# A change to a kernel

A Trainium2 kernel in Tile for eight cores. Each change is traced through the code before it is run; then its result is given, and at the end why.

## The inputs

From the reference program:

~~~python
D_MODEL = 1024
BATCH = 1
SEQ = 256
DEPTH = 1
HEAD_DIM = 64
N_HEADS_MOBA = 8
N_HEADS_RWKV = 8
W_MOBA = N_HEADS_MOBA * HEAD_DIM
W_RWKV = N_HEADS_RWKV * HEAD_DIM
MOBA_BLOCK = 256
MOBA_TOPK = 3
Q_CHUNK = 32
NUM_BUCKETS = 32
MAX_DISTANCE = 1024
D_FF = 2816
DECAY_LORA = 64
AAA_LORA = 64
GATE_LORA = 160
RMS_EPS = 1e-6
GN_EPS = HEAD_DIM * 1e-5
IN_COLS = 3 * W_MOBA + 3 * W_RWKV + 2 * D_MODEL
kernel_name = "hybrid_moba_rwkv7_macaron"
_drawn_inputs = setup_float32
def setup_float32(seed: int = 0) -> dict:
    key = jax.random.key(0)
    ks = iter(jax.random.split(key, 48))
    L, D = DEPTH, D_MODEL
    nrm = lambda shape, s: s * jax.random.normal(next(ks), shape, jnp.float32)
    uni = lambda shape, lo, hi: jax.random.uniform(next(ks), shape, jnp.float32, lo, hi)
    return {
        "x": jax.random.normal(next(ks), (BATCH, SEQ, D), jnp.float32),
        "rel_bias": nrm((NUM_BUCKETS, N_HEADS_MOBA), 0.1),
        "norm_ffn1": 1.0 + nrm((L, D), 0.05),
        "ffn1_gate": _dense(next(ks), (L, D, D_FF), D),
        "ffn1_up": _dense(next(ks), (L, D, D_FF), D),
        "ffn1_down": _dense(next(ks), (L, D_FF, D), D_FF),
        "norm_mix": 1.0 + nrm((L, D), 0.05),
        "w_in": _dense(next(ks), (L, D, IN_COLS), D),
        "mix_rkv": uni((L, 3, W_RWKV), 0.0, 1.0),
        "mix_wag": uni((L, 3, D), 0.0, 1.0),
        "w_lora_a": _dense(next(ks), (L, D, DECAY_LORA), D),
        "w_lora_b": _dense(next(ks), (L, DECAY_LORA, W_RWKV), DECAY_LORA, 0.1),
        "w0": uni((L, W_RWKV), -6.5, -1.5),
        "a_lora_a": _dense(next(ks), (L, D, AAA_LORA), D),
        "a_lora_b": _dense(next(ks), (L, AAA_LORA, W_RWKV), AAA_LORA, 0.1),
        "a0": nrm((L, W_RWKV), 0.1),
        "g_lora_a": _dense(next(ks), (L, D, GATE_LORA), D),
        "g_lora_b": _dense(next(ks), (L, GATE_LORA, W_RWKV), GATE_LORA),
        "k_k": 0.85 + nrm((L, W_RWKV), 0.05),
        "k_a": 1.0 + nrm((L, W_RWKV), 0.05),
        "r_k": nrm((L, N_HEADS_RWKV, HEAD_DIM), 0.1),
        "ln_x_w": 1.0 + nrm((L, W_RWKV), 0.05),
        "ln_x_b": nrm((L, W_RWKV), 0.02),
        "proj_a": _dense(next(ks), (L, W_MOBA, D), W_MOBA),
        "proj_b": _dense(next(ks), (L, W_RWKV, D), W_RWKV),
        "w_out": _dense(next(ks), (L, D, D), D),
        "norm_ffn2": 1.0 + nrm((L, D), 0.05),
        "ffn2_gate": _dense(next(ks), (L, D, D_FF), D),
        "ffn2_up": _dense(next(ks), (L, D, D_FF), D),
        "ffn2_down": _dense(next(ks), (L, D_FF, D), D_FF),
        "norm_final": 1.0 + nrm((D,), 0.05),
    }
def setup_float32(seed=0):
    import zlib
    import numpy as np
    out = dict(_drawn_inputs(seed))
    spreads = {}
    factors = {'rel_bias': 6.669,
     'w_lora_a': 8.0,
     'w_lora_b': 8.0,
     'a_lora_a': 4.762,
     'a_lora_b': 4.783,
     'a0': 4.563,
     'k_k': 5.559,
     'k_a': 3.994,
     'ln_x_w': 4.118,
     'ln_x_b': 8.0,
     'norm_ffn2': 2.935}
    for name, (base, spread) in spreads.items():
        noise = np.random.default_rng([zlib.crc32(name.encode()), seed]).standard_normal(out[name].shape)
        drawn = base * np.exp(spread * noise) if base else spread * noise
        out[name] = __import__('jax').numpy.asarray(drawn.astype(out[name].dtype))
    for name, factor in factors.items():
        out[name] = (out[name] * factor).astype(out[name].dtype)
    return out
def setup_inputs():
    return {k: jnp.asarray(v).astype(jnp.bfloat16) for k, v in setup_float32(0).items()}
~~~

## The kernel

This version passes the check below.

~~~python
import math
import numpy as np
import ml_dtypes
import concourse.bass as bass
import concourse.tile as tile
from concourse import mybir
C8 = ("core_a", "core_b", "hbm")
def input_shard_spec():
    return {
        "rel_bias": (None, C8),
        "ffn1_gate": (None, None, C8),
        "ffn1_up": (None, None, C8),
        "ffn1_down": (None, None, C8),
        "ffn2_gate": (None, None, C8),
        "ffn2_up": (None, None, C8),
        "ffn2_down": (None, None, C8),
        "mix_rkv": (None, None, C8),
        "w_lora_a": (None, C8, None),
        "a_lora_a": (None, C8, None),
        "w_lora_b": (None, None, C8),
        "a_lora_b": (None, None, C8),
        "g_lora_b": (None, None, C8),
        "w0": (None, C8),
        "a0": (None, C8),
        "k_k": (None, C8),
        "k_a": (None, C8),
        "ln_x_w": (None, C8),
        "ln_x_b": (None, C8),
        "r_k": (None, C8, None),
        "proj_a": (None, None, C8),
        "proj_b": (None, None, C8),
        "w_out": (None, None, C8),
        "norm_final": (C8,),
        "norm_mix": (None, C8),
        "norm_ffn2": (None, C8),
    }
BF = mybir.dt.bfloat16
F32 = mybir.dt.float32
OP = mybir.AluOpType
ACTF = mybir.ActivationFunctionType
KAP = 0.5 * math.exp(-0.5)
NEG = -1e30
def _bucket(d):
    if d < 16:
        return d
    starts = [16, 21, 27, 35, 46, 59, 77, 99, 128, 166, 216]
    b = 15
    for s in starts:
        if d >= s:
            b += 1
    return b
def _consts():
    i = np.arange(128)
    eye = (i[:, None] == i[None, :]).astype(np.float32)
    cols = {}
    mats = []
    off = 0
    def add(name, m):
        nonlocal off
        full = np.zeros((128, m.shape[1]), np.float32)
        full[: m.shape[0]] = m
        cols[name] = (off, m.shape[1])
        off += m.shape[1]
        mats.append(full)
    add("eye", eye)
    add("two", 2.0 * eye)
    bd = eye.copy()
    bd[:64, :64] -= 1.0 / 64
    bd = bd[:, :64].copy()
    bd2 = np.zeros((128, 128), np.float32)
    bd2[:64, :64] = bd[:64]
    bd2[64:, 64:] = bd[:64]
    add("cent", bd2)
    blk = np.zeros((128, 128), np.float32)
    blk[:64, :64] = 1.0 / 64
    blk[64:, 64:] = 1.0 / 64
    add("mean64", blk)
    bc = np.zeros((128, 2), np.float32)
    bc[:64, 0] = 1.0
    bc[64:, 1] = 1.0
    add("bcol", bc)
    s, t = i[:, None], i[None, :]
    add("us", (t > s).astype(np.float32))
    add("ui", (t >= s).astype(np.float32))
    add("um1", ((t // 2 == s // 2) & (t > s)).astype(np.float32))
    tt, ss = i[:, None], i[None, :]
    for m in (2, 4, 8, 16, 32, 64):
        add(f"lm{m}", ((tt // (2 * m) == ss // (2 * m)) & (tt // m % 2 == 1) & (ss // m % 2 == 0)).astype(np.float32))
    arr = np.concatenate(mats, 1).astype(ml_dtypes.bfloat16)
    oh = np.zeros((33, 384), np.float32)
    for j in range(383):
        d = 255 - j
        oh[32 if d < 0 else _bucket(d), j] = 1.0
    return arr, cols, oh.astype(ml_dtypes.bfloat16)
def kernel(tc, ins, outs):
    nc = tc.nc
    V, A, PE, SP, PL = nc.vector, nc.scalar, nc.tensor, nc.sync, nc.gpsimd
    carr, cc_, oh = _consts()
    cdram = nc.inline_tensor(carr, name="c_all")
    ohdram = nc.inline_tensor(oh, name="c_oh")
    NC = carr.shape[1]
    CE = 256
    CM = cc_["lm4"][0]
    Wd = ins
    with tc.sbuf_pool(name="sb", bufs=1) as pool, tc.psum_pool(name="ps", bufs=1) as pp, \
            tc.tile_pool(name="dr", bufs=1, space=bass.MemoryType.DRAM) as dp, tc.manual_schedule():
        def sb(name, shape, dt=BF):
            return pool.tile(shape, dt, name=name)
        def ps(tag, name, shape, dt=F32):
            return pp.tile(shape, dt, tag=f"b{tag}", name=name)
        def mm(out, l, r, start, stop):
            PE.matmul(out, lhsT=l, rhs=r, start=start, stop=stop, skip_group_check=True)
        def lnexp():
            A.preload_act_table_set("natural_log_exp_and_others")
        MS = [(0, 128), (128, 128), (256, 96)]
        rA = [sb(f"rA{m}", [w, 8, 256]) for m, (o, w) in enumerate(MS)]
        rB = [sb(f"rB{m}", [w, 8, 256]) for m, (o, w) in enumerate(MS)]
        recv2t = sb("recv2", [128, 8, 288])
        recv2 = recv2t[:, :, 32:288]
        recg = sb("recg", [128, 8, 64])
        lwa = sb("lwa", [128, 8, 128])
        recv3 = sb("recv3", [128, 8, 128])
        recv8 = sb("recv8", [128, 8, 128])
        recv4 = sb("recv4", [128, 8, 256])
        recv5 = sb("recv5", [128, 8, 256])
        recs2 = sb("recs2", [128, 8, 2])
        recs5 = sb("recs5", [128, 8, 2])
        R7 = [sb(f"recv7{h}", [128, 8, 129]) for h in range(2)]
        HV = [slice(0, 128), slice(128, 256)]
        slots = {}
        for h in range(2):
            for m in range(3):
                slots["A", h, m] = rA[m][:, :, HV[h]]
                slots["B", h, m] = rB[m][:, :, HV[h]]
            slots["2", h] = recv2[:, :, HV[h]]
            slots["4", h] = recv4[:, :, HV[h]]
            slots["5", h] = recv5[:, :, HV[h]]
            slots["7", h] = R7[h][:]
        slots["3"], slots["8"], slots["s2"], slots["s5"], slots["g"], slots["L"] = recv3[:], recv8[:], recs2[:], recs5[:], recg[:], lwa[:]
        names = list(slots)
        cm = tc.collective(replica_groups=[list(range(8))], shared_outs=[r[:] for r in rA + rB + [recv2t, recg, lwa, recv3, recv8, recv4, recv5, recs2, recs5] + R7], sems=len(names))
        cc = cm.__enter__()
        xt = sb("xt", [128, 2, 1024])
        row1 = sb("row1", [8, 128])
        cst = sb("cst", [128, NC])
        SP.dma_start(out=xt[:, 0, :], in_=Wd["x"][0, 0:128, :])
        A.dma_start(out=cst[:, 0:CE], in_=cdram[:, 0:CE])
        SP.dma_start(out=row1[:], in_=Wd["norm_ffn1"][0, :].rearrange("(f p) -> f p", p=128))
        SP.dma_start(out=xt[:, 1, :], in_=Wd["x"][0, 128:256, :])
        lnexp()
        def cn(name, rows=128):
            o, w = cc_[name]
            return cst[0:rows, o:o + w]
        g1w = sb("g1", [128, 8, 352])
        u1w = sb("u1", [128, 8, 352])
        for k in (slice(0, 4), slice(4, 8)):
            SP.dma_start(out=g1w[:, k, :], in_=Wd["ffn1_gate"][0, :, :].rearrange("(k p) c -> p k c", p=128)[:, k, :])
        for k in (slice(0, 4), slice(4, 8)):
            SP.dma_start(out=u1w[:, k, :], in_=Wd["ffn1_up"][0, :, :].rearrange("(k p) c -> p k c", p=128)[:, k, :])
        def hcols(m):
            return bass.DynSlice(m, 128, step=2) if m < 2 else slice(256, 352)
        def load_down(tag, d, gate=None):
            v = d[0, :, :].rearrange("(r c) f -> c r f", r=8)
            t01 = sb(f"d{tag}01", [128, 8, 256])
            t2 = sb(f"d{tag}2", [96, 8, 128])
            if gate is not None:
                for t in (t01, t2):
                    V.tensor_copy(t[0:1, 0, 0:1], gate)
            SP.dma_start(out=t01[:], in_=d[0, :, :].rearrange("(r c) f -> r c f", r=8)[:, 0:256, :].rearrange("r (j m) f -> j r (m f)", m=2))
            SP.dma_start(out=t2[:], in_=v[256:352, :, :])
            return [t01[:, :, 0:128], t01[:, :, 128:256], t2[:]]
        lws = sb("lws", [128, 128])
        lg = sb("lg", [128, 8, 160])
        SP.dma_start(out=lws[:, 0:64], in_=Wd["w_lora_a"][0, :, :])
        SP.dma_start(out=lws[:, 64:128], in_=Wd["a_lora_a"][0, :, :])
        pid = nc.sync.partition_id()
        d1w = load_down("1", Wd["ffn1_down"])
        ppid = PE.partition_id()
        rmt = sb("rm", [128, 288], F32)
        rm = rmt[:, 32:288]
        tgx = sb("tgx", [128, 64])
        rows = sb("rows", [27, 128])
        srow = sb("srow", [10, 64])
        rb = sb("rb", [33, 1])
        ohs = sb("ohs", [33, 384])
        ones = sb("ones", [128, 128], F32)
        onecol = sb("onecol", [128, 1])
        onesb = sb("onesb", [128, 128])
        V.memset(onesb[:], 1.0)
        eps = sb("eps", [128, 2], F32)
        zer = sb("zer", [128, 256])
        V.memset(zer[:], 0.0)
        V.memset(rb[:], NEG)
        V.memset(ones[:], 1.0)
        V.memset(onecol[:], 1.0)
        V.memset(eps[:, 0:1], 1e-6)
        V.memset(eps[:, 1:2], 64e-5)
        PL.dma_start(out=rows[3:27, :], in_=Wd["mix_wag"][0, :, :].rearrange("a (f p) -> (a f) p", p=128))
        for i, n in enumerate(("norm_mix", "norm_ffn2")):
            PL.dma_start(out=rows[i:i + 1, :], in_=Wd[n][:, :])
        PL.dma_start(out=rows[2:3, :], in_=Wd["norm_final"].rearrange("(o p) -> o p", o=1))
        for i, n in enumerate(("w0", "a0", "k_k", "k_a")):
            PL.dma_start(out=srow[i:i + 1, :], in_=Wd[n][:, :])
        for i, n in enumerate(("ln_x_w", "ln_x_b")):
            SP.dma_start(out=srow[4 + i:5 + i, :], in_=Wd[n][:, :])
        SP.dma_start(out=srow[6:7, :], in_=Wd["r_k"][0, :, :])
        SP.dma_start(out=srow[7:10, :], in_=Wd["mix_rkv"][0, :, :])
        SP.dma_start(out=rb[0:32, :], in_=Wd["rel_bias"][:, :])
        SP.dma_start(out=ohs[:], in_=ohdram[:, :])
        win = Wd["w_in"][0, :, :].rearrange("(k p) c -> p k c", p=128)
        lb = sb("lb", [128, 64])
        w6 = sb("w6", [128, 8, 384])
        lgb1 = sb("lgb1", [128, 64])
        lgb2 = sb("lgb2", [32, 64])
        wgab = sb("wgab", [128, 8, 256])
        pa2 = sb("pa2", [128, 8, 128])
        pb2 = sb("pb2", [128, 8, 128])
        wo = sb("wo", [128, 8, 128])
        g2w = sb("g2", [128, 8, 352])
        u2w = sb("u2", [128, 8, 352])
        W6OFF = (2048, 1536, 2560, 512, 1024, 0)
        def load_w6(i):
            SP.dma_start(out=w6[:, :, 64 * i:64 * i + 64], in_=win[:, :, bass.ds(pid * 64 + W6OFF[i], 64)])
        incs = {}
        def gather(key, src):
            incs[key] = cc.remote_dma_broadcast_einops(slots[key], src, remote_sem=cc.sems[names.index(key)], repeat="R p f -> S p R f")
        def wait(key):
            cc.wait_inc(cc.sems[names.index(key)], incs[key], acquire=[slots[key]])
        wcount = [0]
        def warm(bank, dep, n):
            wcount[0] += 1
            pw_ = ps(bank, f"warm{wcount[0]}", [128, 256])
            for _ in range(n):
                mm(pw_[0:128, :], dep[:, 0:128], dep, True, True)
        warm(3, zer[:], 8)
        psv = ps(2, "psv", [128, 16], BF)
        PE.transpose(psv[:, 0:8], row1[:], cn("eye")[0:8, 0:8])
        V1 = sb("V1", [128, 8], F32)
        junk = sb("junk", [128, 1024])
        ssq = sb("ssq", [128, 2], F32)
        V.tensor_copy(V1[:], psv[:, 0:8])
        hT = sb("hT", [128, 8, 256])
        lnt = sb("lnt", [128, 2], F32)
        rs1 = sb("rs1", [128, 2], F32)
        dg = sb("dg", [128, 2, 128])
        for i in range(2):
            A.activation(junk[:], xt[:, i, :], ACTF.Square, accum_out=ssq[:, i:i + 1])
        A.activation(lnt[:], ssq[:], ACTF.Ln, scale=1.0 / 1024, bias=eps[:, 0:1])
        A.activation(rs1[:], lnt[:], ACTF.Exp, scale=-0.5)
        A.preload_act_table_set("silu_and_others")
        for i in range(2):
            for f4 in range(2):
                pt = ps(4 + 2 * i + f4, f"pt{i}{f4}", [128, 4, 128])
                for j in range(4):
                    f = 4 * f4 + j
                    PE.matmul(pt[:, j, :], lhsT=xt[:, i, 128 * f:128 * f + 128], rhs=cn("eye"), start=True, stop=True)
                if i == 1 and f4 == 1:
                    for t in range(2):
                        V.tensor_scalar(dg[:, t, :], cn("eye"), rs1[:, t:t + 1], None, OP.mult)
                V.tensor_tensor(hT[:, 4 * f4:4 * f4 + 4, 128 * i:128 * i + 128], pt[:], V1[:, 4 * f4:4 * f4 + 4].unsqueeze(2).to_broadcast([128, 4, 128]), OP.mult)
        rn1 = sb("rn1", [128, 256], F32)
        def ffn_bank(tag, h, m):
            return ps(3 * h + m, f"gu{tag}{h}{m}", [128, 2, 128])
        def ffn_mm(p, h, m, j, src, wgt, ks=range(8)):
            o, w = MS[m]
            for k in ks:
                mm(p[0:w, j, :], wgt[:, k, hcols(m)], src[:, k, HV[h]], j == 0 and k == 0, k == 7)
        def ffn_us(tag, h, m, p, rstd):
            o, w = MS[m]
            us = sb(f"us{tag}{h}{m}", [128, 2, 128])
            sv = sb(f"sv{tag}{h}{m}", [128, 128])
            V.tensor_tensor(us[0:w, :, :], p[0:w, :, :], rstd[0:w, HV[h]].unsqueeze(1).to_broadcast([w, 2, 128]), OP.mult)
            A.activation(sv[0:w, :], us[0:w, 0, :], ACTF.Silu)
            return tag, h, m, us, sv
        def ffn_hd(t):
            tag, h, m, us, sv = t
            o, w = MS[m]
            hd = sb(f"hid{tag}{h}{m}", [w, 128])
            V.tensor_tensor(hd[:], us[0:w, 1, :], sv[0:w, :], OP.mult)
            gather((tag, h, m), hd[:])
            return hd
        def down(tag, h, rr, dw, pd, start):
            for m in range(3):
                wait((tag, h, m))
                for r in range(8):
                    mm(pd[:], dw[m][:, r, :], rr[m][:, r, HV[h]], start and m == 0 and r == 0, m == 2 and r == 7)
        gu = {}
        for h in range(2):
            for m in range(3):
                gu[h, m] = ffn_bank("A", h, m)
        for ks in (range(4), range(4, 8)):
            for m in range(3):
                ffn_mm(gu[0, m], 0, m, 0, hT, g1w, ks)
        prx = ps(6, "prx", [128, 256])
        for i in range(2):
            PE.matmul(prx[:, 128 * i:128 * i + 128], lhsT=onesb[:], rhs=dg[:, i, :], start=True, stop=True)
        V.tensor_copy(rn1[:], prx[:])
        for m in range(2):
            ffn_mm(gu[1, m], 1, m, 0, hT, g1w)
        us = {}
        for m in range(2):
            ffn_mm(gu[0, m], 0, m, 1, hT, u1w, range(4))
        def up(h, m):
            ffn_mm(gu[h, m], h, m, 1, hT, u1w, range(4, 8) if h == 0 and m < 2 else range(8))
            us[h, m] = ffn_us("A", h, m, gu[h, m], rn1)
        up(0, 0)
        up(0, 1)
        ffn_hd(us[0, 0])
        up(0, 2)
        ffn_hd(us[0, 1])
        up(1, 0)
        ffn_hd(us[0, 2])
        up(1, 1)
        ffn_hd(us[1, 0])
        ffn_hd(us[1, 1])
        pv2 = ps(0, "pv2", [128, 32], BF)
        ffn_mm(gu[1, 2], 1, 2, 0, hT, g1w)
        up(1, 2)
        hd = ffn_hd(us[1, 2])
        PE.transpose(pv2[:, 0:27], rows[:], cn("eye")[0:27, 0:27])
        gather("L", lws[:])
        lnexp()
        VB = sb("VB", [128, 27], F32)
        V.tensor_copy(VB[:], pv2[:, 0:27])
        pss = ps(1, "pss", [128, 16])
        for h in range(2):
            PE.matmul(pss[64 * h:64 * h + 64, 0:10], lhsT=srow[:], rhs=cn("eye")[0:10, 0:10], start=True, stop=True)
        VS = sb("VS", [128, 16], F32)
        V.tensor_copy(VS[:, 0:10], pss[:, 0:10])
        rbw = sb("rbw", [33, 128])
        V.tensor_copy(rbw[:], rb[:].to_broadcast([33, 128]))
        px = [ps(6 + h, f"px1{h}", [128, 128]) for h in range(2)]
        for h in range(2):
            mm(px[h][:], xt[:, h, bass.ds(ppid * 128, 128)], cn("two"), True, False)
        pv = ps(2, "pv", [128, 384])
        m1b = sb("m1b", [128, 24])
        m2b = sb("m2b", [128, 24])
        m1 = sb("m1", [128, 24], F32)
        V.tensor_scalar(m1[:], VB[:, 3:27], -1.0, 1.0, OP.mult, OP.add)
        V.tensor_copy(m2b[:], VB[:, 3:27])
        V.tensor_copy(m1b[:], m1[:])
        lw2 = sb("lw2", [128, 8, 128])
        def fold_wa(eng, dst, mv, a, k0=0, k1=8):
            eng.tensor_tensor(dst[:, k0:k1, 64 * a:64 * a + 64], lwa[:, k0:k1, 64 * a:64 * a + 64], mv[:, 8 * a + k0:8 * a + k1].unsqueeze(2).to_broadcast([128, k1 - k0, 64]), OP.mult)
        VH = sb("VH", [128, 3], F32)
        V.tensor_scalar(VH[:, 2:3], VB[:, 1:2], 0.5, None, OP.mult)
        V.tensor_scalar(VS[:, 10:13], VS[:, 7:10], -1.0, 1.0, OP.mult, OP.add)
        V.tensor_scalar(VS[:, 13:14], VS[:, 3:4], 0.5, None, OP.mult)
        V.tensor_scalar(VS[:, 14:15], VS[:, 3:4], -0.5, 1.0, OP.mult, OP.add)
        V.tensor_scalar(VH[:, 0:2], VS[:, 0:2], 0.5, None, OP.mult)
        rk_b = sb("rk_b", [128, 128])
        V.memset(recv2t[:, :, 0:32], 0.0)
        V.memset(rmt[:, 0:32], 0.0)
        V.memset(tgx[:], 0.0)
        gvec = sb("gvec", [128, 384])
        gdr = dp.tile([128, 384], BF, name="gdr")
        x1f = sb("x1f", [128, 256])
        x1g = sb("x1g", [128, 256])
        x1q = sb("x1q", [128, 256])
        x1fg = sb("x1fg", [128, 256], F32)
        def partial(sq, bank, key):
            pq = ps(bank, f"pq{key}", [128, 2])
            for j in range(2):
                PE.matmul(pq[:, j:j + 1], lhsT=sq[:, 128 * j:128 * j + 128], rhs=onecol[:], start=True, stop=True)
            sp_ = sb(f"sp{key}", [128, 2])
            V.tensor_copy(sp_[:], pq[:])
            gather(key, sp_[:])
        down("A", 0, rA, d1w, px[0], False)
        V.tensor_scalar(x1g[:, HV[0]], px[0][:], 0.5, VB[:, 0:1], OP.mult, OP.mult)
        gather(("2", 0), x1g[:, HV[0]])
        A.activation(x1q[:, HV[0]], px[0][:], ACTF.Square, scale=0.5)
        down("A", 1, rA, d1w, px[1], False)
        V.tensor_scalar(x1g[:, HV[1]], px[1][:], 0.5, VB[:, 0:1], OP.mult, OP.mult)
        gather(("2", 1), x1g[:, HV[1]])
        A.activation(x1q[:, HV[1]], px[1][:], ACTF.Square, scale=0.5)
        wait("L")
        V.tensor_copy(w6[0:1, 0, :].rearrange("p (s c) -> p s c", c=64)[:, :, 0], x1g[0:1, 128:134])
        fold_wa(V, lw2, m2b, 0, 0, 4)
        partial(x1q, 5, "s2")
        V.tensor_copy(cst[0:1, CE:CE + 1], x1g[0:1, 0:1])
        fold_wa(V, lw2, m2b, 0, 4, 8)
        fold_wa(V, lw2, m2b, 1)
        PE.matmul(pv[:], lhsT=rbw[:], rhs=ohs[:], start=True, stop=True)
        for h in range(2):
            A.activation(x1f[:, HV[h]], px[h][:], ACTF.Copy, scale=0.5)
        A.dma_start(out=lb[0:64, :], in_=Wd["w_lora_b"][0, :, :])
        A.dma_start(out=lb[64:128, :], in_=Wd["a_lora_b"][0, :, :])
        A.copy(gvec[:], pv[:])
        load_w6(0)
        load_w6(1)
        for i in (2, 3, 4):
            load_w6(i)
        SP.dma_start(out=cst[:, CE:CM], in_=cdram[:, CE:CM])
        load_w6(5)
        lpid = PL.partition_id()
        wait(("2", 0))
        HS = [slice(0, 64), slice(64, 128)]
        CS = [slice(0, 128), slice(128, 256)]
        def mm8(out, w, src, start=True, stop=True, ks=range(8)):
            for k in ks:
                mm(out, w[:, k, :], src[:, k, :], start and k == 0, stop and k == 7)
        pwa = [ps(0, "pwa0", [128, 256]), ps(1, "pwa1", [128, 256])]
        def pwa_mm(h, i):
            w_ = (lwa, lw2)[i]
            for k in range(8):
                mm(pwa[i][:, HV[h]], w_[:, k, :], recv2[:, k, HV[h]], h == 0 and k == 0, h == 1 and k == 7)
        def rstd_bc(tag, s_, bank):
            l_ = sb(f"ls{tag}", [128, 2], F32)
            r_ = sb(f"rc{tag}", [128, 2])
            A.activation(l_[:], s_[:], ACTF.Ln, scale=1.0 / 1024, bias=eps[:, 0:1])
            A.activation(r_[:], l_[:], ACTF.Exp, scale=-0.5)
            pr = ps(bank, f"pr{tag}", [128, 256])
            for j in range(2):
                PE.matmul(pr[:, 128 * j:128 * j + 128], lhsT=r_[:, j:j + 1].to_broadcast([128, 128]), rhs=cn("eye"), start=True, stop=True)
            return pr, l_
        wait("s2")
        s2r = sb("s2r", [128, 2], F32)
        V.tensor_reduce(s2r[:], recs2[:].rearrange("p r t -> p t r"), mybir.AxisListType.X, OP.add)
        for t in (lg[0:1, 0, 0:1], wgab[0:1, 0, 0:1], wgab[0:1, 0, 128:129]):
            V.tensor_copy(t, x1g[0:1, 0:1])
        SP.dma_start(out=gdr[:], in_=gvec[:])
        SP.dma_start(out=lg[:], in_=Wd["g_lora_a"][0, :, :].rearrange("(k p) c -> p k c", p=128))
        SP.dma_start(out=cst[:, CM:], in_=cdram[:, CM:])
        G = sb("G", [128, 256])
        gd = gdr[:]
        SP.dma_start(out=G[:], in_=bass.AP(gd.tensor, gd.offset + 127, [[383, 128], [1, 256]]))
        SP.dma_start(out=wgab[:, :, 0:128], in_=win[:, :, bass.ds(pid * 128 + 3072, 128)])
        SP.dma_start(out=lgb1[:], in_=Wd["g_lora_b"][0, 0:128, :])
        SP.dma_start(out=lgb2[:], in_=Wd["g_lora_b"][0, 128:160, :])
        SP.dma_start(out=wgab[:, :, 128:256], in_=win[:, :, bass.ds(pid * 128 + 4096, 128)])
        for h in range(2):
            SP.dma_start(out=pa2[64 * h:64 * h + 64, :, :], in_=Wd["proj_a"][0, :, :].rearrange("(h p) c -> p h c", p=64))
            SP.dma_start(out=pb2[64 * h:64 * h + 64, :, :], in_=Wd["proj_b"][0, :, :].rearrange("(h p) c -> p h c", p=64))
        SP.dma_start(out=wo[:], in_=Wd["w_out"][0, :, :].rearrange("(k p) c -> p k c", p=128))
        SP.dma_start(out=g2w[:], in_=Wd["ffn2_gate"][0, :, :].rearrange("(k p) c -> p k c", p=128))
        pwa_mm(0, 0)
        wait(("2", 1))
        pwa_mm(1, 0)
        pwa_mm(0, 1)
        prm, rln = rstd_bc("m", s2r, 7)
        rcm = sb("rcm", [128, 2], F32)
        pwa_mm(1, 1)
        rmc = sb("rmc", [128, 129], F32)
        V.memset(rmc[0:64, 0:1], 1.0)
        A.copy(rm, prm[:])
        A.activation(rcm[:], rln[:], ACTF.Exp, scale=-0.5)
        A.copy(rmc[64:128, :], prm[64:128, 127:256])
        A.copy(rmc[0:64, 1:129], prm[0:64, 0:128])
        A.preload_act_table_set("exp_and_others")
        def split_start(bank, name, n):
            p = ps(bank, name, [128, n, 129])
            mm(p[:, :, 0], zer[:, 0:128], zer[:, 0:n], True, False)
            return p
        def split_proj(p, i, c0, src):
            for k in range(8):
                mm(p[0:64, i, 1:129], w6[:, k, c0:c0 + 64], src[:, k, 0:128], False, k == 7)
                mm(p[64:128, i, 0:129], w6[:, k, c0:c0 + 64], src[:, k, 127:256], False, k == 7)
        pk = split_start(2, "pk", 1)
        split_proj(pk, 0, 0, recv2)
        prv = split_start(3, "prv", 2)
        split_proj(prv, 0, 64, recv2)
        pka = ps(4, "pka", [128, 256])
        kav = sb("kav", [128, 256])
        pq_ = ps(2, "pqa", [64, 256])
        qa = sb("qa", [64, 256])
        wa1 = sb("wa1", [128, 256])
        wa2 = sb("wa2", [128, 257])
        V.memset(wa2[:, 0:1], 0.0)
        cx = sb("cx", [128, 129], F32)
        V.memset(cx[:, 0:1], -128.0)
        V.tensor_tensor(wa1[:], pwa[0][:], rm[:], OP.mult)
        V.tensor_tensor(wa2[:, 1:257], pwa[1][:], rm[:], OP.mult)
        V.tensor_tensor(wa1[:], wa1[:], wa2[:, 1:257], OP.subtract)
        hwa = sb("hwa", [128, 256])
        V.tensor_tensor(hwa[:], wa1[:], wa2[:, 0:256], OP.add)
        A.activation(hwa[0:64, :], hwa[0:64, :], ACTF.Tanh)
        pzw = ps(5, "pzw", [128, 128])
        pza = ps(7, "pza", [128, 128])
        for c in range(2):
            PE.matmul(pza[64 * c:64 * c + 64, :], lhsT=lb[64:128, :], rhs=hwa[64:128, 128 * c:128 * c + 128], start=True, stop=True)
        for c in range(2):
            PE.matmul(pzw[64 * c:64 * c + 64, :], lhsT=lb[0:64, :], rhs=hwa[0:64, 128 * c:128 * c + 128], start=True, stop=True)
        split_proj(prv, 1, 128, recv2)
        tk = sb("tk", [128, 129])
        uk = sb("uk", [128, 129])
        kmix = sb("kmix", [128, 128])
        thw = sb("thw", [128, 128], F32)
        tha = sb("tha", [128, 128])
        V.tensor_tensor(tk[:], pk[:, 0, :], rmc[:], OP.mult)
        trv = sb("trv", [128, 2, 129])
        V.tensor_scalar(uk[:], tk[:], VS[:, 8:9], None, OP.mult)
        A.activation(thw[:], pzw[:], ACTF.Tanh, scale=0.5, bias=VH[:, 0:1])
        A.activation(tha[:], pza[:], ACTF.Tanh, scale=0.5, bias=VH[:, 1:2])
        V.scalar_tensor_tensor(kmix[:], tk[:, 1:129], VS[:, 11:12], uk[:, 0:128], OP.mult, OP.add)
        kkr = sb("kkr", [128, 128])
        V.tensor_scalar(kkr[:], kmix[:], VS[:, 2:3], None, OP.mult)
        V.tensor_tensor_scan(cx[:, 1:129], thw[:], ones[:], -128.0, OP.add, OP.add)
        E = sb("E", [128, 129])
        Ef = sb("Ef", [128, 1], F32)
        Ei = sb("Ei", [128, 128])
        kk2 = sb("kk2", [128, 128])
        A.activation(kk2[:], kkr[:], ACTF.Square)
        A.activation(E[:], cx[:], ACTF.Exp, scale=-KAP)
        A.activation(Ei[:], cx[:, 1:129], ACTF.Exp, scale=KAP)
        pn = ps(0, "pn", [128, 2])
        PE.matmul(pn[:], lhsT=kk2[:], rhs=cn("bcol"), start=True, stop=True)
        mm8(pka[:], w6[:, :, 192:320], recv2, ks=range(0, 5))
        nmx = sb("nmx", [128, 2], F32)
        nn = sb("nn", [128, 2], F32)
        aa = sb("aa", [128, 128])
        V.tensor_scalar(aa[:], tha[:], 0.5, 0.5, OP.mult, OP.add)
        kka = sb("kka", [128, 128])
        V.tensor_tensor(kka[:], kkr[:], aa[:], OP.mult)
        ar = sb("ar", [128, 2, 128])
        V.scalar_tensor_tensor(ar[:, 0, :], kkr[:], -1.0, E[:, 0:128], OP.mult, OP.mult)
        bt = sb("bt", [128, 128])
        V.tensor_scalar(nmx[:], pn[:], 1e-24, None, OP.max)
        V.tensor_tensor(bt[:], kka[:], Ei[:], OP.mult)
        V.reciprocal(nn[:], nmx[:])
        V.tensor_tensor(trv[:], prv[:], rmc[:].unsqueeze(1).to_broadcast([128, 2, 129]), OP.mult)
        hm = sb("hm", [128, 8, 33])
        xg = sb("xg", [128, 8, 32])
        own = bass.ds(lpid * 32 + 31, 33)
        PL.tensor_tensor(hm[:], recv2t[:, :, own], rmt[:, own].unsqueeze(1).to_broadcast([128, 8, 33]), OP.mult)
        PL.tensor_tensor(xg[:], hm[:, :, 0:32], hm[:, :, 1:33], OP.subtract)
        PL.tensor_tensor(xg[:], xg[:], m2b[:, 16:24].unsqueeze(2).to_broadcast([128, 8, 32]), OP.mult)
        PL.tensor_tensor(xg[:], xg[:], hm[:, :, 1:33], OP.add)
        f1 = sb("f1", [128, 128])
        kp = sb("kp", [128, 128])
        kt = sb("kt", [128, 128])
        PL.tensor_scalar(f1[:], tha[:], VS[:, 13:14], VS[:, 14:15], OP.mult, OP.add)
        PL.tensor_tensor(kp[:], kmix[:], f1[:], OP.mult)
        PL.tensor_tensor(kt[:], kp[:], Ei[:], OP.mult)
        Bm = [sb(f"Bm{c}", [128, 256]) for c in range(2)]
        T = [sb(f"T{c}", [128, 2, 128]) for c in range(2)]
        Xs = [sb(f"Xs{c}", [128, 128]) for c in range(2)]
        tm = [sb(f"tm{c}", [128, 128]) for c in range(2)]
        pbs = [ps(6 + c, f"pb{c}", [128, 128]) for c in range(2)]
        for c in range(2):
            PE.matmul(pbs[c][:], lhsT=bt[HS[c], :], rhs=ar[HS[c], 0, :], start=True, stop=True)
        pTs = [ps(c, f"pT{c}", [128, 2, 128]) for c in range(2)]
        for c in range(2):
            for j in range(2):
                mm(pTs[c][:, j, :], cn("eye"), cn("eye"), j == 0, False)
        mm8(pka[:], w6[:, :, 192:320], recv2, ks=range(5, 8))
        urv = sb("urv", [128, 2, 129])
        rce = sb("rce", [128, 2], F32)
        A.activation(urv[:, 0, :], trv[:, 0, :], ACTF.Copy, scale=VS[:, 7:8])
        for c in range(2):
            V.scalar_tensor_tensor(tm[c][:], pbs[c][:], nn[:, c:c + 1], cn("um1"), OP.mult, OP.mult)
        for c in range(2):
            V.scalar_tensor_tensor(Bm[c][:, 0:128], pbs[c][:], nn[:, c:c + 1], cn("us"), OP.mult, OP.mult)
        for c in range(2):
            mm(pTs[c][:, 0, :], tm[c][:], cn("eye"), False, True)
            mm(pTs[c][:, 1, :], cn("eye"), tm[c][:], False, True)
            A.copy(T[c][:], pTs[c][:])
        A.activation(urv[:, 1, :], trv[:, 1, :], ACTF.Copy, scale=VS[:, 9:10])
        A.copy(kav[64:128, :], pka[64:128, :])
        mm8(pq_[:], w6[:, :, 320:384], recv2, ks=range(0, 3))
        rmix = sb("rmix", [128, 128])
        V.scalar_tensor_tensor(rmix[:], trv[:, 0, 1:129], VS[:, 10:11], urv[:, 0, 0:128], OP.mult, OP.add)
        V.tensor_tensor(ar[:, 1, :], rmix[:], E[:, 1:129], OP.mult)
        def level(m, fd=(), fm=(), fe=()):
            pX = [ps(6 + c, f"pX{m}{c}", [128, 128]) for c in range(2)]
            pY = [ps(c, f"pY{m}{c}", [128, 2, 128]) for c in range(2)]
            for c in range(2):
                PE.matmul(pX[c][:], lhsT=Bm[c][:, 0:128], rhs=T[c][:, 0, :], start=True, stop=True)
                V.tensor_tensor(Xs[c][:], pX[c][:], cn(f"lm{m}"), OP.mult)
            for c in range(2):
                if m < 64:
                    mm(pY[c][:], cn("eye"), T[c][:], True, False)
                else:
                    mm(pY[c][:, 1, :], cn("eye"), T[c][:, 1, :], True, False)
            for f in fd:
                f()
            for c in range(2):
                if m < 64:
                    mm(pY[c][:, 0, :], T[c][:, 1, :], Xs[c][:], False, True)
                mm(pY[c][:, 1, :], Xs[c][:], T[c][:, 1, :], False, True)
                if m < 64:
                    A.copy(T[c][:], pY[c][:])
                else:
                    A.copy(T[c][:, 1, :], pY[c][:, 1, :])
                for f in (fm if c == 0 else fe):
                    f()
        bh = sb("bh", [128, 2, 128])
        DC = math.exp(-128.0 * KAP)
        def d_bh():
            V.tensor_scalar(Ef[:], E[:, 128:129], DC, None, OP.mult)
            V.tensor_scalar(bh[64:128, 0, :], bt[0:64, :], Ef[0:64, :], None, OP.mult)
            V.tensor_scalar(bh[64:128, 1, :], kt[0:64, :], Ef[0:64, :], None, OP.mult)
            PL.tensor_tensor(rkp[:], rmix[:], kp[:], OP.mult)
        vmix = sb("vmix", [128, 128])
        rkp = sb("rkp", [128, 128])
        VC = sb("VC", [128, 2, 64])
        VA = sb("VA", [128, 2, 64])
        Km = [sb(f"Km{c}", [128, 256]) for c in range(2)]
        usui = cst[:, cc_["us"][0]:cc_["us"][0] + 256]
        Pn = sb("Pn", [128, 2, 256])
        mx = sb("mx", [128, 2], F32)
        sm = sb("sm", [128, 2], F32)
        rc = sb("rc", [128, 2], F32)
        Ls = [sb(f"L{i}", [128, 128 * (i + 1)], F32) for i in range(2)]
        Pe = [sb(f"Pe{i}", [128, 128 * (i + 1)]) for i in range(2)]
        PT = sb("PT", [128, 3, 128])
        Ya = sb("Ya", [128, 128])
        XB = sb("XB", [128, 256])
        XK = sb("XK", [128, 256])
        W = sb("W", [128, 4, 64])
        sgx = sb("sgx", [128, 64])
        tab = sb("tab", [128, 2, 256], F32)
        bank = {}
        bulk_list = []
        def mk_gab():
            pgab = bank["pgab"] = ps(2, "pgab", [128, 2, 256])
            for j in range(2):
                for k in range(8):
                    bulk_list.append((pgab[:, j, :], wgab[:, k, 128 * j:128 * j + 128], recv2[:, k, :], j == 0 and k == 0, k == 7))
        def bulk(n):
            for _ in range(min(n, len(bulk_list))):
                mm(*bulk_list.pop(0))
        def d_ka():
            V.tensor_tensor(kav[0:64, :], pka[0:64, :], rm[0:64, :], OP.mult)
            V.tensor_scalar(rk_b[:], cn("mean64"), VS[:, 6:7], 64.0, OP.mult, OP.mult)
            V.tensor_scalar(rce[:], rcm[:], 0.125, None, OP.mult)
        def d_uv():
            PL.tensor_scalar(vmix[:], trv[:, 1, 1:129], VS[:, 12:13], None, OP.mult)
            PL.tensor_tensor(vmix[:], vmix[:], urv[:, 1, 0:128], OP.add)
        def p_km():
            bank["km"] = [ps(5, "pkm0", [128, 256]), ps(3, "pkm1", [128, 256])]
            for c in range(2):
                PE.matmul(bank["km"][c][:], lhsT=kt[HS[c], :], rhs=ar[HS[c], :, :], start=True, stop=True)
        def d_km(c):
            V.tensor_tensor(Km[c][:], bank["km"][c][:], usui, OP.mult)
        def p_s():
            pS = bank["pS"] = ps(4, "pS", [128, 2, 256])
            for i in range(2):
                n = 128 * (i + 1)
                PE.matmul(pS[:, i, 0:n], lhsT=qa[:, CS[i]], rhs=kav[0:64, 0:n], start=True, stop=True)
        def d_s(i):
            pS = bank["pS"]
            n = 128 * (i + 1)
            g0 = 128 if i == 0 else 0
            V.scalar_tensor_tensor(Ls[i][:], pS[:, i, 0:n], rce[:, i:i + 1], G[:, g0:g0 + n], OP.mult, OP.add)
        def d_mx(i):
            V.tensor_reduce(mx[:, i:i + 1], Ls[i][:], mybir.AxisListType.X, OP.max, negate=True)
        def p_v():
            pvc = bank["pvc"] = ps(5, "pvc", [128, 2, 2, 64])
            PE.matmul(pvc[:, 0, :, :], lhsT=vmix[:], rhs=cn("cent"), start=True, stop=True)
        def p_va():
            for c in range(2):
                PE.matmul(bank["pvc"][:, 1, c, :], lhsT=kav[64:128, CS[c]], rhs=cn("eye")[64:128, 64:128], start=True, stop=True)
        def a_v():
            A.copy(VC[:], bank["pvc"][:, 0, :, :])
        def a_va():
            for c in range(2):
                A.activation(VA[:, c, :], bank["pvc"][:, 1, c, :], ACTF.Copy, scale=rcm[:, c:c + 1])
        def a_sm(i):
            A.activation(Pe[i][:], Ls[i][:], ACTF.Exp, bias=mx[:, i:i + 1], accum_out=sm[:, i:i + 1])
        def d_sm(i):
            n = 128 * (i + 1)
            V.reciprocal(rc[:, i:i + 1], sm[:, i:i + 1])
            V.tensor_scalar(Pn[:, i, 0:n], Pe[i][:], rc[:, i:i + 1], None, OP.mult)
        def p_x():
            pxb = ps(3, "pxb", [128, 2, 256])
            PE.matmul(pxb[:, 0, :], lhsT=bh[64:128, 0, :], rhs=ar[64:128, :, :], start=True, stop=True)
            PE.matmul(pxb[:, 1, :], lhsT=bh[64:128, 1, :], rhs=ar[64:128, :, :], start=True, stop=True)
            bank["pxb"] = pxb
        def a_xb():
            A.activation(XB[:], bank["pxb"][:, 0, :], ACTF.Copy, scale=nn[:, 0:1])
        def d_xk():
            V.tensor_copy(XK[:], bank["pxb"][:, 1, :])
        def p_w0():
            pw0 = bank["pw0"] = ps(3, "pw0", [128, 64])
            PE.matmul(pw0[:, 0:64], lhsT=Km[0][:, 0:128], rhs=VC[:, 0, :], start=True, stop=True)
        def p_qb():
            pw0 = bank["pw0b"] = ps(3, "pw0b", [128, 128])
            PE.matmul(pw0[:], lhsT=bt[HS[0], :], rhs=ar[HS[0], 1, :], start=True, stop=True)
            pw1 = bank["pw1"] = ps(5, "pw1", [128, 128])
            PE.matmul(pw1[:], lhsT=bt[HS[1], :], rhs=ar[HS[1], 1, :], start=True, stop=True)
        def d_w0():
            V.tensor_copy(W[:, 0, :], bank["pw0"][:, 0:64])
        def d_qb(c):
            V.scalar_tensor_tensor(Bm[c][:, 128:256], bank["pw0b"][:] if c == 0 else bank["pw1"][:], nn[:, c:c + 1], cn("ui"), OP.mult, OP.mult)
        def p_t():
            psT = ps(4, "psT", [128, 3, 128], BF)
            nb = 0
            for i in range(2):
                for j in range(i + 1):
                    PE.transpose(psT[:, nb, :], Pn[:, i, CS[j]], cn("eye"))
                    nb += 1
            bank["psT"] = psT
        def a_t():
            A.copy(PT[:], bank["psT"][:])
        def p_ya():
            pya = ps(4, "pya", [128, 128])
            PE.matmul(pya[0:64, :], lhsT=VA[:, 0, :], rhs=PT[:, 0, :], start=True, stop=True)
            PE.matmul(pya[64:128, :], lhsT=VA[:, 0, :], rhs=PT[:, 1, :], start=True, stop=False)
            PE.matmul(pya[64:128, :], lhsT=VA[:, 1, :], rhs=PT[:, 2, :], start=False, stop=True)
            bank["pya"] = pya
        def a_ya():
            V.tensor_copy(Ya[:], bank["pya"][:])
            gather("8", Ya[:])
        def u2_gate(h, src):
            V.tensor_copy(u2w[0:1, 4 * h, 0:1], src[0:1, 0:1])
            SP.dma_start(out=u2w[:, 4 * h:4 * h + 4, :], in_=Wd["ffn2_up"][0, :, :].rearrange("(k p) c -> p k c", p=128)[:, 4 * h:4 * h + 4, :])
        def a_tab():
            for j in range(2):
                V.tensor_tensor(tab[:, j, :], bank["pgab"][:, j, :], rm[:], OP.mult)
                A.activation(tab[:, j, :], tab[:, j, :], ACTF.Tanh, scale=0.5)
        def p_gl():
            pgx = bank["pgx"] = ps(2, "pgx", [128, 64])
            for k in range(8):
                mm(pgx[:, 0:32], lg[:, k, 0:128], xg[:, k, :], k == 0, False)
        def p_gl2():
            pgx = bank["pgx"]
            for k in range(8):
                mm(pgx[0:32, 32:64], lg[:, k, 128:160], xg[:, k, :], False, k == 7)
        def a_gl():
            pgx = bank["pgx"]
            A.activation(tgx[:, 0:32], pgx[:, 0:32], ACTF.Tanh, scale=0.5)
            A.activation(tgx[0:32, 32:64], pgx[0:32, 32:64], ACTF.Tanh, scale=0.5)
        def d_gl():
            V.tensor_scalar(sgx[:], tgx[:], 0.5, 0.5, OP.mult, OP.add)
            gather("g", sgx[:])
        gbv = sb("gbv", [128, 128], F32)
        def p_bn():
            pbn = bank["pbn"] = ps(4, "pbn", [128, 128])
            PE.matmul(pbn[:], lhsT=rk_b[:], rhs=rkp[:], start=True, stop=True)
        def d_bn():
            V.tensor_tensor(gbv[:], bank["pbn"][:], vmix[:], OP.mult)
        B = lambda n: (lambda: bulk(n))
        L = lambda f, *a: (lambda: f(*a))
        pqm = lambda a, b: L(mm8, pq_[:], w6[:, :, 320:384], recv2, True, True, range(a, b))
        level(2, (), (), (p_km, pqm(3, 5), d_ka, d_bh, d_uv))
        level(4, (), (), (pqm(5, 8), L(A.copy, qa[:], pq_[:]), L(d_km, 0), L(d_km, 1)))
        level(8, (), (), (p_s, p_gl, L(d_s, 0)))
        level(16, (), (), (p_v, p_x, p_gl2, L(d_s, 1), L(d_mx, 0), L(d_mx, 1), a_xb, a_v, a_gl))
        mk_gab()
        level(32, (), (), (p_bn, p_va, B(1), d_gl, d_xk, L(a_sm, 0), L(a_sm, 1)))
        level(64, (p_w0,), (), (B(2), d_w0, d_bn, L(d_sm, 0), L(d_sm, 1), L(u2_gate, 0, W[:, 0, :]), a_va))
        pwo = ps(6, "pwo", [128, 64])
        PE.matmul(pwo[:], lhsT=T[0][:, 1, :], rhs=W[:, 0, :], start=True, stop=True)
        V.tensor_copy(W[:, 1, :], pwo[:])
        lnexp()
        p_qb()
        d_qb(0)
        pwb = ps(7, "pwb", [128, 64])
        PE.matmul(pwb[:], lhsT=Km[1][:, 0:128], rhs=VC[:, 1, :], start=True, stop=False)
        PE.matmul(pwb[:], lhsT=XK[:, 0:128], rhs=VC[:, 0, :], start=False, stop=False)
        PE.matmul(pwb[:], lhsT=XB[:, 0:128], rhs=W[:, 1, :], start=False, stop=True)
        V.tensor_copy(W[:, 2, :], pwb[:])
        d_qb(1)
        p_t()
        a_t()
        wait("g")
        pgg = ps(1, "pgg", [128, 128])
        def p_gg(c):
            pv_ = pgg[HS[c], :].rearrange("p (r t) -> p r t", r=4)
            PE.matmul(pv_, lhsT=lgb2[:], rhs=recg[0:32, 4 * c:4 * c + 4, 32:64], start=True, stop=False)
            PE.matmul(pv_, lhsT=lgb1[:], rhs=recg[:, 4 * c:4 * c + 4, 0:32], start=False, stop=True)
        p_gg(0)
        pwc = ps(6, "pwc", [128, 64])
        PE.matmul(pwc[:], lhsT=T[1][:, 1, :], rhs=W[:, 2, :], start=True, stop=True)
        V.tensor_copy(W[:, 3, :], pwc[:])
        p_gg(1)
        gw = sb("gw", [128, 128], F32)
        V.tensor_scalar(gw[:], pgg[:], VS[:, 4:5], None, OP.mult)
        py = ps(0, "py", [128, 128])
        PE.matmul(py[0:64, :], lhsT=VC[:, 0, :], rhs=Km[0][:, 128:256], start=True, stop=False)
        PE.matmul(py[0:64, :], lhsT=W[:, 1, :], rhs=Bm[0][:, 128:256], start=False, stop=True)
        PE.matmul(py[64:128, :], lhsT=VC[:, 1, :], rhs=Km[1][:, 128:256], start=True, stop=False)
        PE.matmul(py[64:128, :], lhsT=VC[:, 0, :], rhs=XK[:, 128:256], start=False, stop=False)
        PE.matmul(py[64:128, :], lhsT=W[:, 1, :], rhs=XB[:, 128:256], start=False, stop=False)
        PE.matmul(py[64:128, :], lhsT=W[:, 3, :], rhs=Bm[1][:, 128:256], start=False, stop=True)
        p_ya()
        a_ya()
        ysq = sb("ysq", [128, 128])
        A.activation(ysq[:], py[:], ACTF.Square)
        pvr = ps(7, "pvr", [128, 128])
        PE.matmul(pvr[:], lhsT=cn("mean64"), rhs=ysq[:], start=True, stop=True)
        bulk(16)
        V.scalar_tensor_tensor(gbv[:], gbv[:], VS[:, 5:6], pgg[:], OP.add, OP.mult)
        yg = sb("yg", [128, 128], F32)
        V.tensor_tensor(yg[:], py[:], gw[:], OP.mult)
        lv = sb("lv", [128, 128], F32)
        rv = sb("rv", [128, 128], F32)
        A.activation(lv[:], pvr[:], ACTF.Ln, bias=eps[:, 1:2])
        A.activation(rv[:], lv[:], ACTF.Exp, scale=-0.5)
        V.tensor_tensor(yg[:], yg[:], rv[:], OP.mult)
        Yb = sb("Yb", [128, 128])
        V.tensor_tensor(Yb[:], yg[:], gbv[:], OP.add)
        gather("3", Yb[:])
        V.tensor_copy(u2w[0:1, 4, 0:1], Yb[0:1, 0:1])
        SP.dma_start(out=u2w[:, 4:8, :], in_=Wd["ffn2_up"][0, :, :].rearrange("(k p) c -> p k c", p=128)[:, 4:8, :])
        A.preload_act_table_set("exp_and_others")
        bulk(16)
        wait("8")
        def proj(banks, name, w, src):
            o = [ps(banks[c], f"{name}{c}", [128, 128]) for c in range(2)]
            for c in range(2):
                for r in range(8):
                    PE.matmul(o[c][:], lhsT=w[HS[c], r, :], rhs=src[HS[c], r, :], start=(r == 0), stop=(r == 7))
            return o
        a_tab()
        lnexp()
        pma = proj((3, 4), "pma", pa2, recv8)
        mA = sb("mA", [128, 256], F32)
        for c in range(2):
            V.scalar_tensor_tensor(mA[:, CS[c]], tab[:, 0, CS[c]], 1.0, pma[c][:], OP.add, OP.mult)
        warm(1, recv2[:, 0, :], 4)
        wait("3")
        pmb = proj((5, 7), "pmb", pb2, recv3)
        mB = sb("mB", [128, 256], F32)
        mg = sb("mg", [128, 256])
        for c in range(2):
            V.scalar_tensor_tensor(mB[:, CS[c]], tab[:, 1, CS[c]], 1.0, pmb[c][:], OP.add, OP.mult)
            V.tensor_tensor(mg[:, CS[c]], mA[:, CS[c]], mB[:, CS[c]], OP.add)
            gather(("4", c), mg[:, CS[c]])
        po = [ps(h, f"po{h}", [128, 128]) for h in range(2)]
        for h in range(2):
            mm(po[h][:], cn("two"), x1f[:, HV[h]], True, False)
        warm(2, recv2[:, 0, :], 11)
        dgf = sb("dgf", [128, 128])
        V.tensor_scalar(dgf[:], cn("eye"), VB[:, 2:3], None, OP.mult)
        pnf = ps(3, "pnf", [128, 128])
        mm(pnf[:], onesb[:], dgf[:], True, True)
        nfb = sb("nfb", [128, 128], F32)
        V.tensor_scalar(nfb[:], pnf[:], 0.5, None, OP.mult)
        x2f = sb("x2f", [128, 256])
        x2g = sb("x2g", [128, 256])
        x2q = sb("x2q", [128, 256])
        for h in range(2):
            wait(("4", h))
            for k in range(8):
                mm(po[h][:], wo[:, k, :], recv4[:, k, HV[h]], False, k == 7)
            V.tensor_scalar(x2g[:, HV[h]], po[h][:], VH[:, 2:3], None, OP.mult)
            gather(("5", h), x2g[:, HV[h]])
            A.activation(x2q[:, HV[h]], po[h][:], ACTF.Square, scale=0.5)
            A.activation(x2f[:, HV[h]], po[h][:], ACTF.Copy, scale=0.5)
        warm(6, recv2[:, 0, :], 3)
        partial(x2q, 7, "s5")
        d2w = load_down("2", Wd["ffn2_down"], x2g[0:1, 128:129])
        warm(6, recv2[:, 0, :], 2)
        rn = sb("rn", [128, 256], F32)
        gu = {}
        for h in range(2):
            for m in range(3):
                gu[h, m] = ffn_bank("B", h, m)
        wait(("5", 0))
        for m in range(3):
            for j, wt in enumerate((g2w, u2w)):
                ffn_mm(gu[0, m], 0, m, j, recv5, wt)
                if m == 1 and j == 0:
                    wait("s5")
                    s5r = sb("s5r", [128, 2], F32)
                    V.tensor_reduce(s5r[:], recs5[:].rearrange("p r t -> p t r"), mybir.AxisListType.X, OP.add)
                    prn, _ = rstd_bc("n", s5r, 7)
                    A.preload_act_table_set("silu_and_others")
                    V.tensor_copy(rn[:], prn[:])
        wait(("5", 1))
        us = []
        for m in range(3):
            us.append(ffn_us("B", 0, m, gu[0, m], rn))
            if m:
                ffn_hd(us[m - 1])
        for m in range(3):
            for j, wt in enumerate((g2w, u2w)):
                ffn_mm(gu[1, m], 1, m, j, recv5, wt)
            if m == 0:
                ffn_hd(us[2])
            us.append(ffn_us("B", 1, m, gu[1, m], rn))
            ffn_hd(us[3 + m])
        lnexp()
        px3 = [ps(6 + h, f"px3{h}", [128, 128]) for h in range(2)]
        pl = sb("pl", [128, 2, 129])
        sst = sb("sst", [128, 2], F32)
        lnf = sb("lnf", [128, 2], F32)
        rsf = sb("rsf", [128, 2], F32)
        ot = sb("ot", [128, 2, 8, 128])
        for h in range(2):
            mm(px3[h][:], x2f[:, HV[h]], cn("two"), True, False)
        for h in range(2):
            for m in range(3):
                wait(("B", h, m))
                for r in range(8):
                    mm(px3[h][:], rB[m][:, r, HV[h]], d2w[m][:, r, :], False, m == 2 and r == 7)
            with nc.allow_low_precision(reason="one rounding of a 128-term sum"):
                A.activation(junk[:, 0:128], px3[h][:], ACTF.Square, scale=0.5, accum_out=pl[:, h, 128:129])
            V.tensor_tensor(pl[:, h, 0:128], px3[h][:], nfb[:], OP.mult)
            gather(("7", h), pl[:, h, :])
        for h in range(2):
            wait(("7", h))
            V.tensor_reduce(sst[:, h:h + 1], R7[h][:, :, 128], mybir.AxisListType.X, OP.add)
            A.activation(lnf[:, h:h + 1], sst[:, h:h + 1], ACTF.Ln, scale=1.0 / 1024, bias=eps[:, 0:1])
            A.activation(rsf[:, h:h + 1], lnf[:, h:h + 1], ACTF.Exp, scale=-0.5)
            V.tensor_scalar(ot[:, h, 0:6, :], R7[h][:, 0:6, 0:128], rsf[:, h:h + 1], None, OP.mult)
            A.activation(ot[:, h, 6:8, :], R7[h][:, 6:8, 0:128], ACTF.Copy, scale=rsf[:, h:h + 1])
            SP.dma_start(out=outs[0][0, 128 * h:128 * h + 128, :], in_=ot[:, h, :, :].rearrange("p r f -> p (r f)"))
        cm.__exit__(None, None, None)
~~~

## The check

Each version is built for the chip and then run in the instruction-level simulator with its race detector on. The run must end, and the outputs must be finite and agree with the reference within bounds. A version can fail by a data race, a semaphore race, a deadlock, NaN or inf, wrong values, a read of memory that it has not written, or a refusal by the build. The simulator fills memory that was never written with NaN and refuses most reads of bytes that still belong to an earlier tile. Tile gives a tile its slot at its first write; tiles of one tag take their slots in the order in which the code first writes them, while other ready work may be reordered; a deadlock over slots is found when the kernel is built.

## Change 1, to the kernel above

~~~diff
--- before.py
+++ after.py
@@ -676,6 +676,7 @@
         def p_qb():
             pw0 = bank["pw0b"] = ps(3, "pw0b", [128, 128])
             PE.matmul(pw0[:], lhsT=bt[HS[0], :], rhs=ar[HS[0], 1, :], start=True, stop=True)
+        def p_qb1():
             pw1 = bank["pw1"] = ps(5, "pw1", [128, 128])
             PE.matmul(pw1[:], lhsT=bt[HS[1], :], rhs=ar[HS[1], 1, :], start=True, stop=True)
         def d_w0():
@@ -683,7 +684,7 @@
         def d_qb(c):
             V.scalar_tensor_tensor(Bm[c][:, 128:256], bank["pw0b"][:] if c == 0 else bank["pw1"][:], nn[:, c:c + 1], cn("ui"), OP.mult, OP.mult)
         def p_t():
-            psT = ps(4, "psT", [128, 3, 128], BF)
+            psT = ps(7, "psT", [128, 3, 128], BF)
             nb = 0
             for i in range(2):
                 for j in range(i + 1):
@@ -738,7 +739,7 @@
         level(16, (), (), (p_v, p_x, p_gl2, L(d_s, 1), L(d_mx, 0), L(d_mx, 1), a_xb, a_v, a_gl))
         mk_gab()
         level(32, (), (), (p_bn, p_va, B(1), d_gl, d_xk, L(a_sm, 0), L(a_sm, 1)))
-        level(64, (p_w0,), (), (B(2), d_w0, d_bn, L(d_sm, 0), L(d_sm, 1), L(u2_gate, 0, W[:, 0, :]), a_va))
+        level(64, (p_w0,), (), (B(2), d_w0, L(u2_gate, 0, W[:, 0, :]), L(d_sm, 0), L(d_sm, 1), a_va))
         pwo = ps(6, "pwo", [128, 64])
         PE.matmul(pwo[:], lhsT=T[0][:, 1, :], rhs=W[:, 0, :], start=True, stop=True)
         V.tensor_copy(W[:, 1, :], pwo[:])
@@ -750,22 +751,19 @@
         PE.matmul(pwb[:], lhsT=XK[:, 0:128], rhs=VC[:, 0, :], start=False, stop=False)
         PE.matmul(pwb[:], lhsT=XB[:, 0:128], rhs=W[:, 1, :], start=False, stop=True)
         V.tensor_copy(W[:, 2, :], pwb[:])
-        d_qb(1)
-        p_t()
-        a_t()
+        p_qb1()
         wait("g")
         pgg = ps(1, "pgg", [128, 128])
         def p_gg(c):
             pv_ = pgg[HS[c], :].rearrange("p (r t) -> p r t", r=4)
             PE.matmul(pv_, lhsT=lgb2[:], rhs=recg[0:32, 4 * c:4 * c + 4, 32:64], start=True, stop=False)
             PE.matmul(pv_, lhsT=lgb1[:], rhs=recg[:, 4 * c:4 * c + 4, 0:32], start=False, stop=True)
-        p_gg(0)
         pwc = ps(6, "pwc", [128, 64])
         PE.matmul(pwc[:], lhsT=T[1][:, 1, :], rhs=W[:, 2, :], start=True, stop=True)
         V.tensor_copy(W[:, 3, :], pwc[:])
-        p_gg(1)
-        gw = sb("gw", [128, 128], F32)
-        V.tensor_scalar(gw[:], pgg[:], VS[:, 4:5], None, OP.mult)
+        p_t()
+        d_qb(1)
+        d_bn()
         py = ps(0, "py", [128, 128])
         PE.matmul(py[0:64, :], lhsT=VC[:, 0, :], rhs=Km[0][:, 128:256], start=True, stop=False)
         PE.matmul(py[0:64, :], lhsT=W[:, 1, :], rhs=Bm[0][:, 128:256], start=False, stop=True)
@@ -773,12 +771,17 @@
         PE.matmul(py[64:128, :], lhsT=VC[:, 0, :], rhs=XK[:, 128:256], start=False, stop=False)
         PE.matmul(py[64:128, :], lhsT=W[:, 1, :], rhs=XB[:, 128:256], start=False, stop=False)
         PE.matmul(py[64:128, :], lhsT=W[:, 3, :], rhs=Bm[1][:, 128:256], start=False, stop=True)
+        ysq = sb("ysq", [128, 128])
+        A.activation(ysq[:], py[:], ACTF.Square)
+        a_t()
+        p_gg(0)
+        p_gg(1)
+        gw = sb("gw", [128, 128], F32)
+        V.tensor_scalar(gw[:], pgg[:], VS[:, 4:5], None, OP.mult)
+        pvr = ps(6, "pvr", [128, 128])
+        PE.matmul(pvr[:], lhsT=cn("mean64"), rhs=ysq[:], start=True, stop=True)
         p_ya()
         a_ya()
-        ysq = sb("ysq", [128, 128])
-        A.activation(ysq[:], py[:], ACTF.Square)
-        pvr = ps(7, "pvr", [128, 128])
-        PE.matmul(pvr[:], lhsT=cn("mean64"), rhs=ysq[:], start=True, stop=True)
         bulk(16)
         V.scalar_tensor_tensor(gbv[:], gbv[:], VS[:, 5:6], pgg[:], OP.add, OP.mult)
         yg = sb("yg", [128, 128], F32)
~~~

### Trace

1. Hunks, in order.
 - `p_qb` is split: `p_qb` keeps pw0b (tag b3), and the new `p_qb1` writes pw1 (tag b5).
 - psT moves from tag b4 to b7, shape [128, 3, 128] bf16.
 - The `level(64)` tail loses `d_bn` and runs `u2_gate(0, ...)` before the two `d_sm` calls.
 - After the W[:, 2] copy, `d_qb(1)`, `p_t`, `a_t` give way to `p_qb1()`. `p_gg(0)`, `p_gg(1)` and gw leave the pwc area; `p_t`, `d_qb(1)`, `d_bn` follow the W[:, 3] copy.
 - After py come ysq, `a_t`, both `p_gg`, gw, pvr (b7 to b6), then `p_ya`, `a_ya`.

2. Tag b5. Does pw1 take a bank with a reader still to come? The earlier tile is pvc: written by `p_v` and `p_va`, read by `a_v` (level 16) and `a_va`, the last item of the level 64 tail. `p_qb1` is written after all of these. The reader of pw1 is `d_qb(1)`, through `bank["pw1"]`, set in `p_qb1`. The next b5 tile is pmb0, much later. The split leaves no early read of the dictionary: `d_qb(0)` uses only `bank["pw0b"]`.

3. Tag b4. pbn is written by `p_bn` in level 32, and its only reader `d_bn` now comes after the W[:, 3] copy. Is another b4 tile written in between? psT was the candidate and now sits in b7. The next is pya, in `p_ya`, after `d_bn`. Then pma1 follows `a_ya`. pbn thus stays whole until its read, and V reaches `d_bn` without depending on pya.

4. Tag b7. The order is pX641, pwb, psT, pmb1. pX641 is read by the Xs[1] product; pwb is read by `V.tensor_copy(W[:, 2, :], pwb[:])`, ahead of `p_t`. psT is read by `a_t`, ahead of pmb1. psT takes 3*128*2 = 768 bytes, within a 2048-byte bank. The trips of `p_t` are (0,0), (1,0), (1,1), giving nb = 0, 1, 2, so all three slices that `a_t` copies are written. The Trainium skill's PSUM page says that a 2-byte transpose clears the bank's bits and overwrites. No accumulation group is open in b7: pwb has closed, and pmb1 opens with start at r == 0.

5. Tag b6. The order is pX640, pwo, pwc, pvr, later warm and px3. pwc is read by the W[:, 3] copy before pvr's matmul. pvr is read by the Ln into lv. The warm tile on 6 comes after gather "5", so no reader is left behind.

6. Tags b0 and b1. pgg's first write now follows py. The prior b1 tile is pY641, read by `A.copy(T[1][:, 1, :], ...)` in level 64. No b1 tile lies between; warm(1) comes after `gbv` has read pgg. py still follows pY640 in b0. The two `p_gg` calls write partitions 0:64 and 64:128, each with a start matmul, before gw reads all 128.

7. Could the engine orders form a cycle? PE: pwb, pw1, pwc, psT, py, pgg(0), pgg(1), pvr, pya. V: W2, W3, `d_qb(1)`, `d_bn`, gw, Ya, gbv, yg. A: Square, `a_t`, Ln. pwc needs W2, earlier on V. py's last matmul needs W3 and Bm[1][:, 128:256], which need only pwc and pw1. Square needs py; `a_t` needs psT; pvr needs ysq; pya needs PT. Every dependency points back in the code's order, so the queues drain.

8. Is gbv used before it exists? `d_bn` writes it from pbn and vmix; vmix dates from level 2. The fused add follows `a_ya`. gw reads pgg and VS[:, 4:5], both written. ysq is allocated once, its old lines being removed.

9. `u2_gate(0, W[:, 0, :])` still follows `d_w0`, so u2w[0:1, 0, 0:1] gets written data before the DMA into k 0:4. The later gate covers 4:8. Pn is complete, from both `d_sm`, before `p_t`.

10. Collective. `wait("g")` stays where it was and `p_gg` reads recg after it. The gather order remains g, 8, 3, each key with its own semaphore, so no count changes. A slower Ya cannot block "g", whose gather is in level 32.

11. Bank conflicts: ACT's Square and V's yg both read py, and ACT's read of psT (in 7) and V's reads of pbn (in 4) and pgg (in 1) fall in different banks. Tile serializes two engines on one bank within a tile. ACT needs no new table: Square and copies ran under the same preload before.

12. No fault was found. The riskiest access is `d_bn` reading pbn so late; it closes on `psT = ps(7, ...)`, which leaves b4 untouched until `p_ya`. The forecast is a pass.

Verdict before the run: it passes the check (chance of passing: 91 in 100).

### Result

The version passed the check.

## Why change 1 passed

A near version deadlocked:

~~~text
concourse.bass_interp.DeadlockException: Deadlock detected!
Tile psT_968 (needed by I-969, InstMatmult from kernel.py::691) is waiting for a slot of tag 'b4' of pool 'ps' (bufs=1); all of that tag's slots are held by pbn_917.
If the tiles on a line above must be live at the same time, raise bufs= for their tag or give some of them another tag.
Core 0, ins I-970, InstMatmult from kernel.py::691 deadlocked waiting for instruction I-969, InstMatmult from kernel.py::691 to start in instruction I-970
Core 0, ins I-971, InstMatmult from kernel.py::691 deadlocked waiting for instruction I-969, InstMatmult from kernel.py::691 to start in instruction I-971
[cut]
~~~

From that version to this one:

~~~diff
--- before.py
+++ after.py
@@ -685,5 +685,5 @@
             V.scalar_tensor_tensor(Bm[c][:, 128:256], bank["pw0b"][:] if c == 0 else bank["pw1"][:], nn[:, c:c + 1], cn("ui"), OP.mult, OP.mult)
         def p_t():
-            psT = ps(4, "psT", [128, 3, 128], BF)
+            psT = ps(7, "psT", [128, 3, 128], BF)
             nb = 0
             for i in range(2):
@@ -753,5 +753,4 @@
         V.tensor_copy(W[:, 2, :], pwb[:])
         p_qb1()
-        p_t()
         wait("g")
         pgg = ps(1, "pgg", [128, 128])
@@ -763,4 +762,5 @@
         PE.matmul(pwc[:], lhsT=T[1][:, 1, :], rhs=W[:, 2, :], start=True, stop=True)
         V.tensor_copy(W[:, 3, :], pwc[:])
+        p_t()
         d_qb(1)
         d_bn()
@@ -779,5 +779,5 @@
         gw = sb("gw", [128, 128], F32)
         V.tensor_scalar(gw[:], pgg[:], VS[:, 4:5], None, OP.mult)
-        pvr = ps(7, "pvr", [128, 128])
+        pvr = ps(6, "pvr", [128, 128])
         PE.matmul(pvr[:], lhsT=cn("mean64"), rhs=ysq[:], start=True, stop=True)
         p_ya()
~~~

The weak point is the late `d_bn`. It is the only reader of pbn, the b4 tile that `p_bn` writes in level 32, and it now stands after `V.tensor_copy(W[:, 3, :], pwc[:])`. Any b4 tile that PE must write before pwc would wait for a V read that itself waits for pwc.

The near version had exactly that: `psT = ps(4, ...)`, with `p_t()` before the pwc matmul. Its message names the pair: psT_968, needed by I-969, waits for tag b4, held by pbn_917. I-970 and I-971 wait for I-969 to start; they are likely the other two transposes. PE stops before pwc, so V waits at the W[:, 3] copy and never reaches `d_bn`. The rule, from the message, is that a tag with bufs=1 gives no slot until its tile is released.

Here `psT = ps(7, ...)` follows pwb, whose reader, the W[:, 2] copy, is already ahead on V. `p_t()` also stands after pwc, so pwc no longer depends on psT. Each of these two edits alone breaks that engine cycle on paper (not run). The next b4 tile is now pya, written after `d_bn`. In the kernel before the change `d_bn` ran in level 64, ahead of `p_t`.

The trace in hindsight. The forecast was right. Step 3 decided it: psT was the b4 candidate between `p_bn` and `d_bn`, and it now sits in b7. Steps 4 and 7 finish the argument: pwb is read before `p_t`, and every PE, V and A dependency points back in code order. Recounted: psT holds 3*128*2 = 768 bytes, `p_t` fills slices 0, 1 and 2, and the b5, b6 and b7 tile orders match the code. The pass settles the slot order for the simulator; bank timing on a chip was not run.

To carry over. When a tile's last read is moved later, list the next tile of its tag and check that the engine writing that tile need not do so before work the moved read depends on.
